# A change to a kernel

A Trainium2 kernel in raw Bass. Each change is traced through the code before it is run; then its result is given, and at the end why.

## The inputs

From the reference program:

~~~python
D_MODEL = 1024
BATCH = 1
SEQ = 256
DEPTH = 2
N_A_LAYERS = DEPTH // 2
N_B_LAYERS = DEPTH - N_A_LAYERS
MLSTM_HEADS = 4
MLSTM_INNER = 2 * D_MODEL
MLSTM_HEAD_DIM = MLSTM_INNER // MLSTM_HEADS
CONV_WIDTH = 4
MLSTM_CHUNK = 128
ATTN_HEADS = 16
ATTN_HEAD_DIM = D_MODEL // ATTN_HEADS
MOBA_BLOCK = 256
MOBA_TOPK = 3
MOBA_QCHUNK = 32
N_EXPERTS = 16
N_GROUPS = 4
EXPERTS_PER_GROUP = N_EXPERTS // N_GROUPS
MOE_TOPK = 2
D_FF_EXPERT = 512
MOE_ROW_BLOCK = 256
DEEPNORM_ALPHA = (2.0 * DEPTH) ** 0.25
DEEPNORM_BETA = (8.0 * DEPTH) ** -0.25
LN_EPS = 1e-5
N_MOD_PER_LAYER = 6
D_FF = 2816
FFN_RESID = 0.5
EPS = 1e-6
GM_WIDTH = 512
GM_GROUPS = 4
GM_GROUP_DIM = GM_WIDTH // GM_GROUPS
GM_CHUNK = 128
MLA_HEADS = 8
MLA_Q_RANK = 384
MLA_KV_RANK = 256
MLA_NOPE = 64
MLA_ROPE = 32
MLA_QK_DIM = MLA_NOPE + MLA_ROPE
MLA_V = 64
MLA_WIDTH = MLA_HEADS * MLA_V
ROPE_THETA = 10000.0
Q_BLOCK = 128
SSD_HEADS = 8
SSD_HEAD_DIM = 64
SSD_INNER = SSD_HEADS * SSD_HEAD_DIM
SSD_GROUPS = 2
def setup_inputs(seed=0):
    out = dict(first_inputs(seed))
    for name, value in second_inputs(seed + 1).items():
        if name != "x":
            out[name + "_2"] = value
    return out
def setup_inputs(seed=0):
    import zlib
    import numpy as np
    out = dict(_drawn_inputs(seed))
    spreads = {}
    factors = {'a_gn_g': 8.0,
     'a_skip': 8.0,
     'gm_v_norm_2': 7.39,
     'mla_q_norm_2': 8.0,
     'mla_kv_norm_2': 5.56,
     'mla_q_gain_2': 8.0,
     'mla_k_gain_2': 8.0,
     'ssd_conv_b_2': 3.019}
    for name, (base, spread) in spreads.items():
        noise = np.random.default_rng([zlib.crc32(name.encode()), seed]).standard_normal(out[name].shape)
        drawn = base * np.exp(spread * noise) if base else spread * noise
        out[name] = __import__('jax').numpy.asarray(drawn.astype(out[name].dtype))
    for name, factor in factors.items():
        out[name] = (out[name] * factor).astype(out[name].dtype)
    return out
~~~

## The kernel

This version passes the check below. Parts that the changes do not touch are left out, as marked.

~~~python
from contextlib import ExitStack
import numpy as np
import concourse.bass as bass
from concourse import mybir
F32 = mybir.dt.float32
F32R = mybir.dt.float32r
I32 = mybir.dt.int32
ALU = mybir.AluOpType
ACT = mybir.ActivationFunctionType
AX = mybir.AxisListType
P = 128
T = 256
TT = T // P
D = 1024
DC = D // P
# ... lines 16 to 20 left out
NH = 4
# ... lines 22 to 29 left out
NE = 16
NGRP = 4
EPG = NE // NGRP
FE = 512
# ... lines 34 to 55 left out
WSLOTS = 4
WCOLS = DC * (512 + SH)
ADA_FIRST = 4
ADA_UNITS = (DEPTH * 6 + 2) * D // 512
ADA_MID = 3 * D * 2 // 512
ADA_IN = [[n for n in range(ADA_FIRST, ADA_MID) if (n - ADA_FIRST) * 8 // (ADA_MID - ADA_FIRST) == i]
          for i in range(8)]
ADA_HEAD = [[ADA_MID, ADA_MID + 1], [ADA_MID + 2, ADA_MID + 3], [ADA_UNITS - 4, ADA_UNITS - 3], []]
ADA_NORM = {"ln00": [ADA_UNITS - 2, ADA_UNITS - 1, ADA_MID + 4, ADA_MID + 5],
            "ln01": [ADA_MID + 6, ADA_MID + 7, ADA_MID + 8, ADA_MID + 9],
            "ln10": [ADA_MID + 10, ADA_MID + 11]}
HB = 128
SLOTS = 64
PAIRS = NE // 2
PAIR_UNITS = 6
# ... lines 71 to 76 stand in the diff
TABLE = [
    [("c", 8), ("b_ada", 112), ("kvn", 4)],
    [("ln_g", 32), ("ln_b", 32), ("conv_w", 64)],
    [("conv_b", 16), ("gn_g", 16), ("skip", 16), ("ffn1", 16), ("mix", 16), ("ffn2", 16), ("gmv", 8), ("ssdn", 8),
     ("qn", 6)],
    [("conv_w2", 64), ("conv_b2", 16)],
]
SOURCES = {"b_ada": "b_ada", "c": "c", "kvn": "mla_kv_norm_2", "ln_g": "ln_g", "ln_b": "ln_b", "conv_w": "a_conv_w",
           "conv_b": "a_conv_b", "gn_g": "a_gn_g", "skip": "a_skip", "ffn1": "ffn1_norm_2", "mix": "mix_norm_2",
           "ffn2": "ffn2_norm_2", "gmv": "gm_v_norm_2", "ssdn": "ssd_norm_2", "qn": "mla_q_norm_2",
           "conv_w2": "ssd_conv_w_2", "conv_b2": "ssd_conv_b_2"}
class Signal:
    def __init__(self, sem):
        self.sem, self.seen = sem, {}
    def upto(self, who, n=1):
        self.seen[who] = self.seen.get(who, 0) + n
        return self.seen[who]
def build(nc, A, out):
    ctx = ExitStack()
    with ctx:
        def sb(name, shape, dt=F32):
            return ctx.enter_context(nc.sbuf_tensor(name, shape, dt))
        def sem(name):
            return ctx.enter_context(nc.semaphore(name))
        wring = sb("wring", [P, WSLOTS, WCOLS])
        with nc.sbuf_tensor("Xt", [P, TT, D], F32) as Xt:
# ... lines 103 to 105 left out
        with nc.sbuf_tensor("H2", [P, DC, T], F32) as H2:
            pass
        x_hi = sb("x_hi", [P, DC, T])
        with nc.sbuf_tensor("ada_parts", [P, DC * T], F32) as ada_parts:
            pass
        x_lo = sb("x_lo", [P, DC, T])
        with nc.sbuf_tensor("SQ", [P, DC, T], F32) as SQ:
# ... lines 113 to 118 left out
        with nc.sbuf_tensor("S_pair", [P, TT, T], F32) as S_pair:
# ... lines 120 to 127 left out
        with nc.sbuf_tensor("expert_half", [P, D * FE // P // 2], F32) as expert_half:
# ... lines 129 to 151 left out
        with nc.sbuf_tensor("arena", [P, 18904], F32) as arena:
# ... lines 153 to 176 left out
        def view(off, *shape, parts=P):
            n = int(np.prod(shape))
            v = arena[0:parts, off:off + n]
# ... lines 180 to 196 left out
        def kvmod(which, k):
            i = DEPTH * 6 * DC + which * DC + k
            return mods[:, i:i + 1]
        w_landed = [sem(f"w_landed{i}") for i in range(WSLOTS)]
        moe_landed = [sem(f"moe_landed{i}") for i in range(MOE_SLOTS)]
        bank_full = [sem(f"bank_full{i}") for i in range(4)]
        bank_drained = [sem(f"bank_drained{i}") for i in range(4)]
        consts_made = sem("consts_made")
        rows_landed = [sem(f"rows_landed{t}") for t in range(len(TABLE))]
        small_landed = sem("small_landed")
        spatial_landed = sem("spatial_landed")
        x_landed = sem("x_landed")
        out_landed = sem("out_landed")
        pool_steps = sem("pool_steps")
        act_steps = sem("act_steps")
# ... lines 212 to 217 stand in the diff
        sum_ready = Signal(sem("sum_ready"))
        centered = Signal(sem("centered"))
        squared = Signal(sem("squared"))
        conv_summed = Signal(sem("conv_summed"))
        conv_ready = Signal(sem("conv_ready"))
        pad_cleared = Signal(sem("pad_cleared"))
        exp_ready = Signal(sem("exp_ready"))
        plus_one = Signal(sem("plus_one"))
        ln_ready = Signal(sem("ln_ready"))
        rows_made = Signal(sem("rows_made"))
        stab_ready = Signal(sem("stab_ready"))
        emt_ready = Signal(sem("emt_ready"))
        dlog_ready = Signal(sem("dlog_ready"))
        wexp_ready = Signal(sem("wexp_ready"))
# ... lines 232 to 300 left out
        N_CONST = 1
        N_SMALL = 14
        uses = {}
        freed = []
        tags = []
        def bank_of(name):
            return bank[uses[name] % 4]
        def full(name):
            k = uses[name]
            return bank_full[k % 4], k // 4 + 1
        def drained(name):
            k = uses[name]
            return bank_drained[k % 4], k // 4 + 1
        def drain_sem(name):
            return bank_drained[uses[name] % 4]
# ... lines 316 to 326 stand in the diff
        def moe_unit_used(l, n):
            p, m = divmod(n, PAIR_UNITS)
            return full(f"moe{l}.{('g', 'u', 'd1')[m // 2]}{p}")
        split = {}
        def raw_tile(phase, q):
            _, tag, k, cols, m = split[phase][1][q]
            if k == 2:
                o = m * 2 * cols
                return wring[:, tags.index(tag) % WSLOTS, o:o + 2 * cols].rearrange("p (k n) -> p k n", k=2)
            return wring[:, tags.index(tag) % WSLOTS, 0:k * cols].rearrange("p (k n) -> p k n", k=k)[:, :, m * P:(m + 1) * P]
        def part_tile(lo, phase, q):
            k, cols = split[phase][1][q][2:4]
            n = cols if k == 2 else P
            w = (wt_w_in if phase == "w_in" else wt_mix if "mix" in phase else wt_merge)[lo]
            return w[:, q % w.shape[1], 0:k * n].rearrange("p (k n) -> p k n", k=k)
        def tile_done(phase, q):
# ... lines 343 to 345 left out
            return full(name)
# ... lines 347 to 439 left out
        def _(pe):
# ... lines 441 to 449 left out
            def weights(tag, wait=True):
                u = len(tags)
                tags.append(tag)
                freed.append(None)
                if wait:
                    pe.wait_ge(w_landed[u % WSLOTS], 48 * (u // WSLOTS + 1))
                return wring[:, u % WSLOTS, :]
            def used_by(name):
                freed[-1] = full(name)
# ... lines 459 to 497 left out
            def split_by(phase, q):
                freed[-1] = wt_lo_ready, split[phase][0] + q + 1
# ... lines 500 to 506 left out
                    last = mm(b[:, 0:T], ones[:, :], src[:, k, :], start=(k == 0), stop=(k == n - 1))
                filled(name, last)
            pe.wait_ge(consts_made, N_CONST)
            def table(t):
                pe.wait_ge(rows_landed[t], 16 * len(TABLE[t]))
                n = sum(m for _, m in TABLE[t])
                b = fill(f"table{t}")
                filled(f"table{t}", nc.tensor.transpose(b[:, 0:n], prow[0:n, t, :], ident[0:n, 0:n]))
            def turn_x():
                pe.wait_ge(x_landed, 16)
                for kk in range(DC // 2):
                    b = fill(f"x{kk}")
                    for k in range(2 * kk, 2 * kk + 2):
                        for i in range(TT):
                            o = (k % 2) * T + i * P
# ... lines 522 to 535 stand in the diff
                for m in range(4):
                    last = nc.tensor.transpose(b[:, m * P:(m + 1) * P], adar[n % 2][:, m * P:(m + 1) * P], ident[:, :])
                filled(f"adaT{n}", last)
            table(0)
            pe.wait_ge(c_ready, 1)
            for n in range(ADA_FIRST):
                ada_unit(n)
                if n > 0:
                    ada_turn(n - 1)
                if n == 1:
                    turn_x()
            ada_turn(ADA_FIRST - 1)
            for t in range(1, len(TABLE)):
                table(t)
            h_ready.upto("pe", DC)
            for n in range(2 * DI // 512):
                weights(f"a_w_in{n}", wait=False)
# ... lines 553 to 587 left out
            for h in range(NH):
# ... lines 589 to 591 left out
                w = weights(f"qk{h}")[:, 0:2 * DHC * DH].rearrange("p (g k n) -> p g k n", g=2, k=DHC)
# ... lines 593 to 600 left out
                used_by(f"k{h}.{DHC - 1}")
# ... lines 602 to 605 left out
                w = weights(f"v{h}")[:, 0:DHC * DH].rearrange("p (k n) -> p k n", k=DHC)
# ... lines 607 to 612 left out
                used_by(f"v{h}.{TT - 1}")
# ... lines 614 to 638 left out
            def head_out(h, first=0, end=DC):
                if first == 0:
                    weights(f"a_w_out{h}")
                    pe.wait_ge(head_ready.sem, head_ready.upto("pe"))
                u = tags.index(f"a_w_out{h}")
                w = wring[:, u % WSLOTS, 0:DHC * D].rearrange("p (k n) -> p k n", k=DHC)
# ... lines 645 to 651 left out
                freed[u] = y0_summed, (DC // 2) * (h + 1)
# ... lines 653 to 660 left out
            def layer_norm(tag):
                units = ADA_NORM.get(tag, [])
                if tag == "ln01":
                    ada_unit(units[0])
                column_sums(f"{tag}.mean", X, DC, sum_ready)
                if tag == "ln00":
                    ada_unit(units[0])
                elif tag == "ln01":
# ... lines 669 to 671 left out
                if tag == "ln00":
                    ada_unit(units[1])
                    ada_turn(units[0])
                elif tag == "ln01":
                    ada_unit(units[2])
                    ada_turn(units[1])
                elif tag == "ln10":
# ... lines 679 to 704 left out
            def swiglu(tag):
# ... lines 706 to 773 left out
                for s in range(STEPS):
                    tags.append(f"{tag}.{s}")
                    freed.append((w_lo_ready[2], d0 + s + 1))
                down_done.upto("base", STEPS)
            def routing(l):
# ... lines 779 to 798 left out
                units = ADA_NORM[f"ln{l}0"]
# ... lines 800 to 816 left out
            def moe(l):
                def gather(q):
                    def tile(k, n, part):
                        b = bank_of(f"moe{l}.xg{q}.{k // 2}")
# ... lines 821 to 826 left out
                    if q == 0:
                        for k in range(DC):
                            if k % 2 == 0:
                                fill(f"moe{l}.xg{q}.{k // 2}")
                            tile(k, 0, tok_hi)
                    for k in range(DC):
                        name = f"moe{l}.xg{q}.{k // 2}"
# ... lines 834 to 843 left out
                def turn_slots(p):
                    pe.wait_ge(gated_ready, PAIRS * l + p + 1)
                    b = fill(f"moe{l}.S{p}")
# ... lines 847 to 852 left out
                    filled(f"moe{l}.S{p}", last)
                pe.wait_ge(tok_split, 2 * TT * (l + 1))
                pe.wait_ge(slots_ready, PAIRS // 2 * l + 1)
# ... lines 856 to 860 left out
                moe_first.append((len(tags), freed[-WSLOTS:]))
                def unit(p, n, k):
                    n += PAIR_UNITS * p
# ... lines 864 to 874 left out
                def scatter(p):
                    for step in ("S", "d0", "d1"):
                        pe.wait_ge(*drained(f"moe{l}.{step}{p}"))
                    for m in range(DC):
                        if p == PAIRS - 1 and m and m % 2 == 0:
                            last.then_inc(part_scattered, 1)
                        for n, part in enumerate((ye_hi, ye_lo)):
                            last = mm(ysum(m), part[:, m * P:(m + 1) * P].bitcast(F32R), S_e[p % 2].bitcast(F32R),
                                      start=(p == n == 0 and m % 2 == 0), stop=(p == PAIRS - 1 and n == 1 and m % 2 == 1),
                                      skip_group_check=True)
                    last.then_inc(scattered, 1)
                for p in range(PAIRS):
                    if p % 2 == 0:
                        for n in range(4):
                            pe.wait_ge(*drained(f"moe{l}.xg{p // 2}.{n}"))
                    x = XG[:, :, (p % 2) * P:(p % 2 + 1) * P]
                    for n, step in enumerate(("g", "u")):
                        w = [unit(p, 2 * n + e, DC) for e in range(2)]
                        halves(f"moe{l}.{step}{p}", x, DC, w, slice(0, FE))
                    if p == PAIRS // 2:
                        pe.wait_ge(flagged, l + 1)
                        flag = pe.value_load(over_flag[0:1, l:l + 1], min_val=0, max_val=1)
                    if p:
                        scatter(p - 1)
                    if p % 2 and p < PAIRS - 1:
                        pe.wait_ge(slots_ready, PAIRS // 2 * l + (p + 1) // 2 + 1)
                        gather((p + 1) // 2)
                    pe.wait_ge(*drained(f"moe{l}.u{p}"))
                    b = fill(f"moe{l}.hT{p}")
                    for c in range(FE // P):
                        last = nc.tensor.transpose(b[:, c * P:(c + 1) * P], hide[:, c * P:(c + 1) * P], ident[:, :])
                    filled(f"moe{l}.hT{p}", last)
                    if p < PAIRS - 1:
                        turn_slots(p + 1)
                    w = [unit(p, 4 + e, FE // P) for e in range(2)]
                    pe.wait_ge(*drained(f"moe{l}.hT{p}"))
                    for n in range(2):
# ... lines 912 to 918 stand in the diff
            def general(l, last_uses):
                for k in last_uses:
                    pe.wait_ge(bank_drained[k % 4], k // 4 + 1)
                for i in range(TT):
                    last = nc.tensor.transpose(bank[0][0:NE, i * P:(i + 1) * P],
                                               gate_o[:, i, :], ident[:, :])
                last.then_inc(over_filled[l], 1)
                for e in range(0, NE, 2):
                    pe.wait_ge(over_moved[l], e // 2 + 1)
                    for o in range(2):
                        last = mm(bank[0][:, o * T:(o + 1) * T], ident[0:NE, e + o:e + o + 1].broadcast_to([NE, P]), gT,
                                  start=True, stop=True)
                    last.then_inc(over_filled[l], 1)
                w = [wring[:, n, 0:DC * HB].rearrange("p (k n) -> p k n", k=DC) for n in range(2)]
                with pe.Fori(0, NE * (FE // HB)) as i:
# ... lines 934 to 940 left out
                    for m in range(DC):
                        last = mm(ysum(m), wring[:, 2, m * P:(m + 1) * P], hid_o, start=False, stop=False,
                                  skip_group_check=True)
                    last.then_inc(over_down[l], 1)
            def attention(tag, heads, q_of, k_of, v_of, before=None, after=None):
# ... lines 946 to 958 left out
                def values(h):
                    pe.wait_ge(*drained(f"{tag}.p{h}"))
                    b = fill(f"{tag}.o{h}") if h % 2 == 0 else bank_of(f"{tag}.o{h - 1}")
                    r = 64 * (h % 2)
                    mm(b[r:r + 64, 0:T], v_of(h, 0), PTs[h % 2][:, 0, :], start=True, stop=False)
                    last = mm(b[r:r + 64, P:T], v_of(h, 1), PTs[h % 2][:, 1, P:T], start=False, stop=True)
                    if h % 2:
                        filled(f"{tag}.o{h - 1}", last)
                for it in range(heads + 3):
# ... lines 968 to 971 left out
                    if it >= 3:
                        values(it - 3)
                    if after:
                        after(it)
            def moba():
                for n in range(2):
                    w = weights(f"bv{n}")[:, 0:DC * 512].rearrange("p (k n) -> p k n", k=DC)
# ... lines 979 to 986 left out
                    used_by(f"bv{n}.{TT - 1}")
                    if n == 0:
                        ada_unit(ADA_NORM["ln01"][3])
                    ada_turn(ADA_NORM["ln01"][2 + n])
                unit = {}
                for n in range(2):
                    for name in ("bk", "bq", "bo"):
                        unit[f"{name}{n}"] = len(tags)
                        tags.append(f"{name}{n}")
                        freed.append(None)
                def landed(tag, k, cols):
                    u = unit[tag]
                    pe.wait_ge(w_landed[u % WSLOTS], 48 * (u // WSLOTS + 1))
                    return wring[:, u % WSLOTS, 0:k * cols].rearrange("p (k n) -> p k n", k=k)
                def project(m):
                    n, c = divmod(m, 4)
                    for name, src, fresh in (("bk", H2, None), ("bq", H, h_ready if m == 0 else None)):
                        w = landed(f"{name}{n}", DC, 512)
                        product(f"{name}{m}", w[:, :, c * P:(c + 1) * P], src, fresh)
                        if c == 3:
                            freed[unit[f"{name}{n}"]] = full(f"{name}{m}")
                def out_sum(c):
# ... lines 1009 to 1015 left out
                    if c % 4 == 3:
                        freed[unit[f"bo{c // 4}"]] = y1_summed, (DC // 2) * (c + 1)
# ... lines 1018 to 1035 left out
            layer_norm("ln00")
            routing(0)
            moe(0)
            layer_norm("ln01")
            moba()
            layer_norm("ln10")
            routing(1)
            moe(1)
            layer_norm("ln11")
            for l in range(DEPTH):
# ... lines 1046 to 1051 left out
                def unit(tag, k, n):
                    return weights(t + tag)[:, 0:k * n].rearrange("p (k n) -> p k n", k=k)
# ... lines 1054 to 1059 left out
                weights(f"{t}cq", wait=False)
# ... lines 1061 to 1068 left out
                used_by(f"{t}kr1")
                weights(f"{t}xbc0", wait=False)
# ... lines 1071 to 1088 left out
                used_by(f"{t}dt")
# ... lines 1090 to 1094 left out
                used_by(f"{t}q1.1")
# ... lines 1096 to 1100 left out
                used_by(f"{t}kv1.1")
# ... lines 1102 to 1106 left out
                weights(f"{t}u", wait=False)
# ... lines 1108 to 1113 left out
                used_by(f"{t}v1")
# ... lines 1115 to 1123 left out
                weights(f"{t}z", wait=False)
# ... lines 1125 to 1175 left out
                for n in range(NB):
                    for hf in range(2):
                        weights(f"{t}g{n}.{hf}", wait=False)
# ... lines 1179 to 1182 left out
                    weights(f"{t}br{n}", wait=False)
# ... lines 1184 to 1188 left out
                for hf in range(2):
                    weights(f"{t}o{hf}", wait=False)
# ... lines 1191 to 1199 left out
        def _(act):
            f = nc.scalar.activation
            def evac(name, dst, src=None, func=ACT.Copy, last=True, **kw):
                act.wait_ge(*full(name))
# ... lines 1204 to 1206 left out
            for t, rows in enumerate(TABLE):
                r = 0
                for name, n in rows:
                    act.dma_start(prow[r:r + n, t, :], A[SOURCES[name]].flatten().rearrange("(r p) -> r p", p=P)) \
                        .then_inc(rows_landed[t], 16)
                    r += n
                if t == 0:
                    act.dma_start(xin, A["x"][0].rearrange("(i p) d -> p i d", p=P)).then_inc(x_landed, 16)
# ... lines 1215 to 1218 left out
            def ada(n):
                evac(f"ada{n}", adar[n % 2], bank_of(f"ada{n}")[:, :])
            for n in range(ADA_FIRST):
                ada(n)
# ... lines 1223 to 1225 left out
            def high(phase, q):
# ... lines 1227 to 1229 left out
                u = tags.index(tiles[q][1])
                act.wait_ge(w_landed[u % WSLOTS], 48 * (u // WSLOTS + 1))
# ... lines 1232 to 1241 left out
            for n in range(2 * DIC):
# ... lines 1243 to 1249 left out
                if n % 4 == 3:
                    for a in ADA_IN[n // 4]:
                        ada(a)
# ... lines 1253 to 1262 left out
            for h in range(NH):
                for a in ADA_HEAD[h][0:1]:
                    ada(a)
# ... lines 1266 to 1271 left out
                if h == 0:
                    ada(ADA_HEAD[h][1])
# ... lines 1274 to 1276 left out
                else:
# ... lines 1278 to 1280 left out
                    for a in ADA_HEAD[h][1:2]:
                        ada(a)
# ... lines 1283 to 1303 left out
            def layer_norm(tag, outs):
                units = ADA_NORM.get(tag, [])
                if tag == "ln01":
                    ada(units[0])
                squares(centered)
                if tag == "ln00":
                    ada(units[0])
                elif tag == "ln01":
                    ada_turned(units[0], 0)
                    ada(units[1])
# ... lines 1314 to 1322 left out
                if tag == "ln00":
                    ada(units[1])
                    ada_turned(units[0], 0)
                elif tag == "ln01":
                    ada(units[2])
                    ada_turned(units[1], 1)
                elif tag == "ln10":
                    ada(units[0])
# ... lines 1331 to 1341 left out
            def routing(l):
# ... lines 1343 to 1349 left out
                units = ADA_NORM[f"ln{l}0"]
                if l == 0:
                    ada_turned(units[1], 1)
                    ada(units[2])
                    ada(units[3])
                    ada_turned(units[2], 2)
                    ada_turned(units[3], 3)
                else:
                    ada_turned(units[0], 0)
                    ada(units[1])
                    ada_turned(units[1], 1)
            def moe(l):
                def gathered(q):
                    for n in range(4):
                        name = f"moe{l}.xg{q}.{n}"
                        evac(name, XG[:, 2 * n:2 * n + 2, :].rearrange("p k s -> p (k s)"), bank_of(name)[:, :])
                gathered(0)
                for p in range(PAIRS):
                    evac(f"moe{l}.g{p}", sge, bank_of(f"moe{l}.g{p}")[:, :], ACT.Silu)
                    if p == PAIRS // 2:
                        act.wait_ge(flagged, l + 1)
                        flag = act.value_load(over_flag[0:1, l:l + 1], min_val=0, max_val=1)
                    if p % 2 and p < PAIRS - 1:
                        gathered((p + 1) // 2)
                    evac(f"moe{l}.hT{p}", hidT.rearrange("p k s -> p (k s)"), bank_of(f"moe{l}.hT{p}")[:, :])
                    for n in range(2):
                        name = f"moe{l}.d{n}{p}"
                        act.wait_ge(*full(name))
                        f(ye_hi[:, n * 512:(n + 1) * 512].bitcast(F32R), bank_of(name)[:, :], ACT.Copy).then_inc(ye_ready, 1)
                with act.If(flag > 0):
                    act.wait_ge(over_filled[l], 1)
                    f(gT, bank[0][0:NE, 0:T], ACT.Copy).then_inc(over_moved[l], 1)
                    for e in range(0, NE, 2):
                        act.wait_ge(over_filled[l], e // 2 + 2)
                        f(gbc[:, e:e + 2, :].rearrange("p a t -> p (a t)"), bank[0][:, :], ACT.Copy) \
                            .then_inc(over_moved[l], 1)
                    with act.Fori(0, NE) as e:
                        for n in range(FE // HB):
                            act.wait_ge(over_up[l], e * (FE // HB) + n + 1)
                            f(sg_o, bank[1][:, 0:T], ACT.Silu).then_inc(over_silu[l], 1)
            def swiglu(tag, n, gain, l, phase, ahead=False):
                k0, d0, u0 = uses[f"{tag}.0"], n * STEPS, tags.index(f"{tag}.0")
                def high(i, j, part):
                    u = u0 + j
                    act.wait_ge(w_landed[u % WSLOTS], i * 48 + 48 * (u // WSLOTS + 1))
                    f(w_hi[:, j % 2, part, :].bitcast(F32R), wring[:, u % WSLOTS, part * DC * HB:(part + 1) * DC * HB],
# ... lines 1396 to 1420 left out
                for kk in range(0 if tag == "f10" else DC // 2):
                    act.wait_ge(*full(f"{tag}.x{kk}"))
# ... lines 1423 to 1456 left out
            layer_norm("ln00", [(H, h_ready)])
            routing(0)
            moe(0)
# ... lines 1460 to 1463 left out
            layer_norm("ln01", [(H2, h2_ready), (H, h_ready)])
            for n in range(2):
                for i in range(TT):
                    evac(f"bv{n}.{i}", va[:, i, n * 512:(n + 1) * 512], bank_of(f"bv{n}.{i}")[:, :])
                if n == 0:
                    ada(ADA_NORM["ln01"][3])
                ada_turned(ADA_NORM["ln01"][2 + n], 2 + n)
# ... lines 1471 to 1477 left out
            layer_norm("ln10", [(H, h_ready)])
            routing(1)
            moe(1)
# ... lines 1481 to 1487 left out
            for l in range(DEPTH):
# ... lines 1489 to 1577 left out
                for h in range(SH):
                    act.wait_ge(*full(f"{t}ss{h}"))
# ... lines 1580 to 1593 left out
                for n in range(NB):
                    for m in range(DC):
# ... lines 1596 to 1598 left out
                        if m == 0:
# ... lines 1600 to 1606 left out
                            if n:
                                act.wait_ge(*full(f"{t}br{n - 1}.{DC - 1}"))
# ... lines 1609 to 1620 left out
        def _(dve):
# ... lines 1622 to 1634 left out
            def table(t):
                n = sum(m for _, m in TABLE[t])
                dve.wait_ge(*full(f"table{t}"))
                moved(f"table{t}", v.tensor_copy(pcol[:, t, 0:n], bank_of(f"table{t}")[:, 0:n]))
            table(0)
            def ada(n):
                dve.wait_ge(*full(f"adaT{n}"))
                src = bank_of(f"adaT{n}")[:, :].rearrange("p (m g c) -> p m g c", m=4, g=4)[:, :, :, 0]
                moved(f"adaT{n}", v.tensor_reduce(mods[:, 4 * n:4 * n + 4], src, AX.X, ALU.add))
# ... lines 1644 to 1657 left out
            for n in range(ADA_FIRST):
                if n == 1:
                    for kk in range(DC // 2):
                        dve.wait_ge(*full(f"x{kk}"))
                        moved(f"x{kk}", v.tensor_copy(X[:, 2 * kk:2 * kk + 2, :],
                                                      bank_of(f"x{kk}")[:, :].rearrange("p (a t) -> p a t", a=2)))
                ada(n)
# ... lines 1665 to 1699 left out
            for n in range(2 * DIC // 4):
# ... lines 1701 to 1705 left out
                for a in ADA_IN[n]:
                    if a > ADA_FIRST:
                        ada(a - 1)
            ada(ADA_MID - 1)
# ... lines 1710 to 1734 left out
            def mlstm_num(h):
                dve.wait_ge(*full(f"den{h}"))
# ... lines 1737 to 1742 left out
                for a in range(2):
                    name = f"num{h}.{a}"
                    dve.wait_ge(*full(name))
# ... lines 1746 to 1750 left out
                dve.wait_ge(*full(f"gmean{h}"))
# ... lines 1752 to 1769 left out
            for h in range(NH):
                for a in ADA_HEAD[h][0:1]:
                    ada(a)
# ... lines 1773 to 1777 left out
                for i in range(TT):
                    dve.wait_ge(*full(f"v{h}.{i}"))
                    moved(f"v{h}.{i}", v.tensor_copy(vm(h, i), bank_of(f"v{h}.{i}")[:, :]))
                for a in ADA_HEAD[h][1:2]:
                    ada(a)
                if h > 0:
                    mlstm_scaled(h - 1)
                dve.wait_ge(*full(f"mbc{h}"))
# ... lines 1786 to 1789 left out
                dve.wait_ge(*full(f"mS{h}"))
# ... lines 1791 to 1799 left out
            def layer_norm(tag, layer, s, outs=(), between=None):
# ... lines 1801 to 1814 left out
                for m in range(DC):
# ... lines 1816 to 1821 left out
                    else:
                        dve.wait_ge(scattered, PAIRS * (layer + 1))
                    stt(X[:, m, :], ysum(m), mod(layer, s, 2, m), X[:, m, :], ALU.mult, ALU.add) \
                        .then_inc(sum_ready.sem, 1)
                dve.wait_ge(*full(f"{tag}.mean"))
# ... lines 1827 to 1864 left out
            def routing(l):
# ... lines 1866 to 1869 left out
                dve.wait_ge(*full(f"logits{l}"))
                moved(f"logits{l}", v.tensor_copy(nrm[0:NE, 1, :], bank_of(f"logits{l}")[0:NE, 0:T]))
                dve.wait_ge(*full(f"logT{l}"))
# ... lines 1873 to 1907 left out
                dve.wait_ge(*full(f"rank{l}"))
# ... lines 1909 to 1916 left out
            def weigh_slots(l, p):
                dve.wait_ge(slots_ready, PAIRS // 2 * l + p // 2 + 1)
                tt(slot_g, slots4[:, :, 2 * (p % 2):2 * (p % 2) + 2, :], by_slots(gate_t, 2 * p, 2), ALU.mult) \
                    .then_inc(gated_ready, 1)
            def moe(l, later):
# ... lines 1922 to 1929 left out
                dve.wait_ge(*full(f"over{l}"))
# ... lines 1931 to 1933 left out
                def turned(p):
                    name = f"moe{l}.S{p}"
                    dve.wait_ge(*full(name))
# ... lines 1937 to 1939 left out
                for p in range(PAIRS):
                    if p == PAIRS // 2:
                        dve.wait_ge(flagged, l + 1)
                        flag = dve.value_load(over_flag[0:1, l:l + 1], min_val=0, max_val=1)
                    if p < PAIRS - 1:
                        dve.wait_ge(*full(f"moe{l}.S{p}"))
# ... lines 1946 to 1950 left out
                    dve.wait_ge(*drained(f"moe{l}.S{p}"))
                    dve.wait_ge(*drained(f"moe{l}.g{p}"))
                    dve.wait_ge(*full(f"moe{l}.u{p}"))
                    moved(f"moe{l}.u{p}",
                          stt(hide.rearrange("p (k c) -> p c k", k=FE // P),
                              bank_of(f"moe{l}.u{p}")[:, :].rearrange("p (c k) -> p c k", k=FE // P), slot_gate[p % 2],
                              sge.rearrange("p (c k) -> p c k", k=FE // P), ALU.mult, ALU.mult))
                    if p < PAIRS - 1:
                        turned(p + 1)
                    for n in range(2):
                        name = f"moe{l}.d{n}{p}"
                        dve.wait_ge(ye_ready, 2 * PAIRS * l + 2 * p + n + 1)
# ... lines 1963 to 1975 left out
            def swiglu(tag, n, gain, l, ahead):
                k0, d0, u0 = uses[f"{tag}.0"], n * STEPS, tags.index(f"{tag}.0")
                def low(i, j, part):
                    dve.wait_ge(w_hi_ready[part], i * BODY + (d0 + j + 1))
                    tt(w_lo[:, j % 2, part, :].bitcast(F32R),
                       wring[:, (u0 + j) % WSLOTS, part * DC * HB:(part + 1) * DC * HB], w_hi[:, j % 2, part, :],
# ... lines 1982 to 2042 left out
            def attention(tag, heads, score):
# ... lines 2044 to 2046 left out
                def scores(h):
                    name, c, S = f"{tag}.s{h}", 64 + 8 * (h % 2), Ss[h % 2]
                    dve.wait_ge(*full(name))
# ... lines 2050 to 2088 left out
            residual = layer_norm("ln00", 0, 0, [(H, *modulation(0, 1), h_ready)])
            routing(0)
            def norm_ada(tag):
                units = ADA_NORM[tag]
# ... lines 2093 to 2098 left out
            def later():
                residual()
                norm_ada("ln00")
                rotary_angles()
            moe(0, later)
            kv_shift = DEPTH * 6 * DC
            layer_norm("ln01", 0, 1, [(H2, kv_shift, kv_shift + DC, h2_ready), (H, *modulation(1, 0), h_ready)])()
            attention("moba", AH, lambda h, dst, b, i, n: stt(dst, alibi[:, i, 0:n], 2.0 ** (-8.0 * (h + 1) / AH), b,
                                                              ALU.mult, ALU.add))
            norm_ada("ln01")
            residual = layer_norm("ln10", 1, 0, [(H, *modulation(1, 1), h_ready)])
            routing(1)
            def later():
                residual()
                norm_ada("ln10")
            moe(1, later)
# ... lines 2115 to 2130 left out
            for l in range(DEPTH):
# ... lines 2132 to 2134 left out
                for k in range(DC):
                    kk, a = divmod(k, 2)
                    name = f"mx{l}.x{kk}"
                    dve.wait_ge(*full(name))
# ... lines 2139 to 2165 left out
                dve.wait_ge(*full(f"{t}dt"))
# ... lines 2167 to 2176 left out
                for n, src in enumerate((Qt, Kt)):
                    ss = sm[:, 96 + 16 * n:112 + 16 * n]
                    if n:
                        dve.wait_ge(*full(f"{t}wT"))
# ... lines 2181 to 2210 left out
                for g in range(GMG):
                    dve.wait_ge(*full(f"{t}sp{g}"))
# ... lines 2213 to 2219 left out
                for i in range(TT):
                    dve.wait_ge(*full(f"{t}xs{i}"))
# ... lines 2222 to 2224 left out
                for g in range(SG):
                    dve.wait_ge(*full(f"{t}cb{g}"))
# ... lines 2227 to 2231 left out
                def output(c):
                    name = f"{t}y{2 * c}"
                    dve.wait_ge(*full(name))
# ... lines 2235 to 2254 left out
                for n in range(NB):
# ... lines 2256 to 2262 left out
                    for m in range(DC):
                        name, gate = f"{t}br{n}.{m}", sig[n % 2][:, m, :]
                        dve.wait_ge(*full(name))
# ... lines 2266 to 2292 left out
        def _(sp):
            nxt = [0]
            arena_left = [((head_ready.sem, NH), (head_ready.sem, NH), (y0_summed, NH * (DC // 2)), (y0_summed, NH * (DC // 2))),
                          (full("moba.o14"), full("moba.o14"), (y1_summed, DC * (DC // 2)), (y1_summed, DC * (DC // 2)))]
            def slot_free(u):
                if u >= WSLOTS:
                    sp.wait_ge(*freed[u - WSLOTS])
            def load(tag, *pieces):
                u = nxt[0]
                nxt[0] += 1
                assert tags[u] == tag, (tags[u], tag)
                slot_free(u)
                o = 0
                for n, (src, k) in enumerate(pieces):
                    cols = src.shape[1]
                    inc = 48 - 16 * (len(pieces) - 1) if n == 0 else 16
                    sp.dma_start(wring[:, u % WSLOTS, o:o + k * cols].rearrange("p (k n) -> p k n", k=k),
                                 src.rearrange("(k p) n -> p k n", p=P)).then_inc(w_landed[u % WSLOTS], inc)
                    o += k * cols
            def ada(n):
                load(f"ada{n}", (A["w_ada"][:, n * 512:(n + 1) * 512], DC))
            def swiglu(tag, sources):
                u0, d0 = nxt[0], freed[nxt[0]][1] - 1
                assert tags[u0] == f"{tag}.0"
                def step(i, j):
                    u = (u0 + j) % WSLOTS
                    wg, wu, wd = sources(i, j)
                    o = DC * HB
                    for n, src in enumerate((wg, wu)):
                        sp.dma_start(wring[:, u, n * o:(n + 1) * o].rearrange("p (k n) -> p k n", k=DC), src) \
                            .then_inc(w_landed[u], 16)
                    sp.dma_start(wring[:, u, 2 * o:2 * o + D], wd).then_inc(w_landed[u], 16)
                turns, rest = swiglu_turns(STEPS)
                for j in range(BODY):
                    slot_free(u0 + j)
                    step(0, j)
                with sp.Fori(1, turns) as i:
                    for j in range(BODY):
                        sp.wait_ge(w_lo_ready[2], i * BODY + (d0 + j + 1 - BODY))
                        step(i, j)
                for j in range(rest):
# ... lines 2334 to 2341 stand in the diff
                    if p == PAIRS // 2:
                        sp.wait_ge(flagged, l + 1)
# ... lines 2344 to 2355 stand in the diff
                        parts = moe_slot(l, n)
                        k = src.shape[2] // len(parts)
                        for i, part in enumerate(parts):
                            sp.dma_start(part.rearrange("p (k n) -> p k n", k=k),
                                         src[:, e:e + 1, i * k:(i + 1) * k, :].rearrange("p e k n -> p (e k) n")) \
                                .then_inc(moe_landed[n % MOE_SLOTS], 16)
                with sp.If(flag > 0):
                    sp.wait_ge(*moe_unit_used(l, PAIRS * PAIR_UNITS - 1))
                    blocks = FE // HB
                    def block(one, n):
                        for g, src in enumerate(mats_over[0:2]):
                            sp.dma_start(wring[:, g, 0:DC * HB].rearrange("p (k n) -> p k n", k=DC),
                                         src[:, one, :, n * HB:(n + 1) * HB].rearrange("p e k n -> p (e k) n")) \
                                .then_inc(over_landed[l], 16)
                        sp.dma_start(wring[:, 2, 0:D].rearrange("p (k n) -> p k n", k=1),
                                     mats_over[2][:, one, n:n + 1, :].rearrange("p e k n -> p (e k) n")) \
                            .then_inc(over_landed[l], 16)
                    for n in range(blocks):
                        if n:
                            sp.wait_ge(over_down[l], n)
                        block(slice(0, 1), n)
                    with sp.Fori(1, NE) as e:
                        for n in range(blocks):
                            sp.wait_ge(over_down[l], e * blocks + n)
                            block(bass.ds(e, 1), n)
                    sp.wait_ge(over_down[l], NE * blocks)
# ... lines 2382 to 2389 left out
            for n in range(ADA_FIRST):
                ada(n)
            for n in range(2 * DI // 512):
                load(f"a_w_in{n}", (A["a_w_in"][0][:, n * 512:(n + 1) * 512], DC))
                for a in ADA_IN[n]:
                    ada(a)
            with nc.allow_non_contiguous_dma(reason="small tables"):
                sp.wait_ge(x_lo_ready.sem, DC)
                for g in range(2):
                    sp.dma_start(wif[:, :, 32 * g:32 * g + NH],
                                 A["a_w_if"][0][:, g * NH:(g + 1) * NH].rearrange("(k p) n -> p k n", p=P)) \
                        .then_inc(small_landed, 16)
                sp.dma_start(bif[:, :], A["a_b_if"].rearrange("o (g h) -> h (o g)", h=NH)).then_inc(small_landed, 16)
                sp.dma_start(wr[:, :, :], A["moe_w_router"].rearrange("(k p) n -> p k n", p=P)).then_inc(small_landed, 16)
                sp.dma_start(brb[:, :], A["moe_b_router"].partition_broadcast(P)).then_inc(small_landed, 16)
                sp.dma_start(posi[:, :], A["positions_2"].rearrange("o (i p) -> p (o i)", p=P)).then_inc(small_landed, 16)
                sp.dma_start(dtb[:, :, :], A["ssd_dt_bias_2"].partition_broadcast(P)).then_inc(small_landed, 16)
                sp.dma_start(alb[:, :, :], A["ssd_a_log_2"].partition_broadcast(P)).then_inc(small_landed, 16)
                sp.dma_start(gainb[:, 0, :, :], A["mla_q_gain_2"].partition_broadcast(P)).then_inc(small_landed, 16)
                sp.dma_start(gainb[:, 1, :, :], A["mla_k_gain_2"].partition_broadcast(P)).then_inc(small_landed, 16)
                for l in range(DEPTH):
                    for o in range(2):
                        sp.dma_start(dsk[o * SHD:(o + 1) * SHD, l, :],
                                      A["ssd_d_2"][l].rearrange("(c o) -> o c", o=2)[o].partition_broadcast(SHD)) \
                            .then_inc(small_landed, 16)
            for h in range(NH):
                for a in ADA_HEAD[h][0:1]:
                    ada(a)
                load(f"qk{h}", (A["a_wq"][0, h], DHC), (A["a_wk"][0, h], DHC))
                for a in ADA_HEAD[h][1:2]:
                    ada(a)
# ... lines 2421 to 2443 stand in the diff
                    sp.wait_ge(*moe_unit_used(1, PAIRS * PAIR_UNITS - 1))
                    with nc.allow_non_contiguous_dma(reason="small tables"):
                        sp.dma_start(gmw[:, :, :, :], A["gm_w_s_2"].rearrange("l g t s -> t l g s")).then_inc(spatial_landed, 16)
                        sp.dma_start(bsb[:, :, :, :], A["gm_b_s_2"].partition_broadcast(P)).then_inc(spatial_landed, 16)
                t, w = f"m{l}.", A["w_in_2"][l]
                for tag, o, n in (("cq", O_CQ, QR), ("ckv", O_CKV, KVR + ROPE), ("xbc0", O_XBC, 512),
                                  ("xbc1", O_XBC + 512, 512 + SH)):
                    load(t + tag, (w[:, o:o + n], DC))
                load(t + "uq", (A["mla_w_uq_2"][l], QR // P))
                load(t + "ukv", (A["mla_w_ukv_2"][l], KVR // P))
                for tag, o in (("u", O_U), ("v", O_V), ("z", O_Z)):
                    load(t + tag, (w[:, o:o + 512], DC))
                for n in range(NB):
                    for hf in range(2):
                        o = O_G + n * D + hf * 512
                        load(f"{t}g{n}.{hf}", (w[:, o:o + 512], DC))
                    load(f"{t}br{n}", (A["w_branch_2"][l, n], 4))
                for hf in range(2):
                    load(f"{t}o{hf}", (A["w_out_2"][l][:, hf * 512:(hf + 1) * 512], DC))
                swiglu(f"f2{l}", ffn(A["ffn2_w_in_2"][l], A["ffn2_w_out_2"][l]))
            assert nxt[0] == len(tags)
# ... lines 2465 to 2511 left out
_INS = ['x', 'c', 'w_ada', 'b_ada', 'ln_g', 'ln_b', 'a_w_in', 'a_conv_w', 'a_conv_b', 'a_wq', 'a_wk', 'a_wv', 'a_w_if',
# ... lines 2513 to 2532 left out
~~~

## The check

Each version is built for the chip and then run in the instruction-level simulator with its race detector on. The run must end, and the outputs must be finite and agree with the reference within bounds. A version can fail by a data race, a semaphore race, a deadlock, NaN or inf, wrong values, a read of memory that it has not written, or a refusal by the build. The simulator fills memory that was never written with NaN and refuses most reads of bytes that still belong to an earlier tile. The race detector takes semaphore waits and drains, with what follows from them, as order. Queue order serves between TensorE's matmuls and transposes, except in the row-tile case below; on another engine it does not order a compute instruction's write after an earlier compute instruction's read, whatever the distance. It also counts as data races, when nothing orders them, two engines on one PSUM bank and 32-partition quadrant, reads included; two matmuls from different row tiles of one tiling mode into one bank and quadrant; and two Pool instructions in which different Q7 cores both read or both write the same 16 partitions, the cores being counted from each operand's start partition. A wait on an engine's compute instruction covers its earlier compute instructions. Most reads of SBUF or PSUM bytes last written under another tensor's name are refused, padding included.

## Change 1, to the kernel above

~~~diff
--- before.py
+++ after.py
@@ -71,6 +71,7 @@
 MOE_SLOTS = 8
 MOE_EXTRA = (10496, 14592, 6400)
 MOE_SPLIT = 3584
+MOE_AHEAD = MOE_SLOTS - WSLOTS
 BODY = 4
 STEPS = FF // HB
 WBUFS = 3
@@ -212,6 +213,7 @@
         dve_steps = sem("dve_steps")
         consts_derived = sem("consts_derived")
         c_ready = sem("c_ready")
+        ada_landed = [sem(f"ada_landed{i}") for i in range(4)]
         h_ready = Signal(sem("h_ready"))
         h2_ready = Signal(sem("h2_ready"))
         x_ready = Signal(sem("x_ready"))
@@ -316,11 +318,14 @@
         moe_first = []
         def moe_slot(l, n):
             j, size = n % MOE_SLOTS, D * FE // P
-            if j < WSLOTS:
-                return (wring[:, (moe_first[l][0] + j) % WSLOTS, 0:size],)
-            if j - WSLOTS < len(MOE_EXTRA):
-                return (arena[:, MOE_EXTRA[j - WSLOTS]:MOE_EXTRA[j - WSLOTS] + size],)
-            return arena[:, MOE_SPLIT:MOE_SPLIT + size // 2], expert_half[:, :]
+            if j < len(MOE_EXTRA):
+                return (arena[:, MOE_EXTRA[j]:MOE_EXTRA[j] + size],)
+            if j < MOE_AHEAD:
+                return arena[:, MOE_SPLIT:MOE_SPLIT + size // 2], expert_half[:, :]
+            return (wring[:, (moe_first[l][0] + j - MOE_AHEAD) % WSLOTS, 0:size],)
+        def ada_place(i):
+            o = MOE_EXTRA[i % len(MOE_EXTRA)]
+            return arena[:, o:o + DC * 512]
         def moe_unit_landed(l, n):
             j = n % MOE_SLOTS
             return moe_landed[j], 16 * len(moe_slot(l, n)) * (l * len(range(j, PAIRS * PAIR_UNITS, MOE_SLOTS)) + n // MOE_SLOTS + 1)
@@ -522,14 +527,22 @@
                             last = nc.tensor.transpose(b[:, o:o + P], xin[:, i, k * P:(k + 1) * P], ident[:, :])
                     filled(f"x{kk}", last)
             def ada_unit(n):
-                w = weights(f"ada{n}")[:, 0:DC * 512].rearrange("p (k n) -> p k n", k=DC)
+                extra = n in ADA_NORM["ln01"]
+                if extra:
+                    i = ADA_NORM["ln01"].index(n)
+                    pe.wait_ge(ada_landed[i], 16)
+                    w = ada_place(i)
+                else:
+                    w = weights(f"ada{n}")[:, 0:DC * 512]
+                w = w.rearrange("p (k n) -> p k n", k=DC)
                 b = fill(f"ada{n}")
                 for k in range(DC):
                     g = 32 * (k % 4)
                     last = mm(b[g:g + 32, :], cT[:, k:k + 1].broadcast_to([P, 32]), w[:, k, :], start=(k < 4), stop=(k >= DC - 4),
                               skip_group_check=True)
                 filled(f"ada{n}", last)
-                used_by(f"ada{n}")
+                if not extra:
+                    used_by(f"ada{n}")
             def ada_turn(n):
                 pe.wait_ge(*drained(f"ada{n}"))
                 b = fill(f"adaT{n}")
@@ -912,7 +925,7 @@
                         halves(f"moe{l}.d{n}{p}", hidT, FE // P, w, slice(n * 512, (n + 1) * 512))
                 scatter(PAIRS - 1)
                 for j in range(WSLOTS):
-                    freed[j - WSLOTS] = moe_unit_used(l, range(j, PAIRS * PAIR_UNITS, MOE_SLOTS)[-1])
+                    freed[j - WSLOTS] = moe_unit_used(l, range(MOE_AHEAD + j, PAIRS * PAIR_UNITS, MOE_SLOTS)[-1])
                 last_uses = sorted(uses.values())[-4:]
                 with pe.If(flag > 0):
                     general(l, last_uses)
@@ -2334,8 +2347,8 @@
                     sp.wait_ge(w_lo_ready[2], turns * BODY + d0 + j + 1 - BODY)
                     step(turns, j)
                 nxt[0] += STEPS
-            def moe(l):
-                assert nxt[0] == moe_first[l][0]
+            def moe(l, units):
+                assert nxt[0] + sum(len(u) for u in units.values()) == moe_first[l][0]
                 mats = [A[f"moe_w_{name}"][l].rearrange("e (p k) n -> p e k n", p=P) for name in ("gate", "up", "down")]
                 mats_over = [A[f"moe_w_{name}"][l].rearrange("e (k p) n -> p e k n", p=P) for name in ("gate", "up", "down")]
                 for p in range(PAIRS):
@@ -2344,12 +2357,12 @@
                         flag = sp.value_load(over_flag[0:1, l:l + 1], min_val=0, max_val=1)
                     for m in range(PAIR_UNITS):
                         n = PAIR_UNITS * p + m
-                        if n < MOE_SLOTS:
-                            n = (n + WSLOTS) % MOE_SLOTS
-                        if n < WSLOTS:
-                            sp.wait_ge(*moe_first[l][1][n])
+                        for a in units.get(n, []):
+                            ada(a)
+                        if n < MOE_AHEAD:
+                            sp.wait_ge(*arena_left[l][n])
                         elif n < MOE_SLOTS:
-                            sp.wait_ge(*arena_left[l][n - WSLOTS])
+                            sp.wait_ge(*moe_first[l][1][n - MOE_AHEAD])
                         else:
                             sp.wait_ge(*moe_unit_used(l, n - MOE_SLOTS))
                         src, e = mats[n % PAIR_UNITS // 2], 2 * (n // PAIR_UNITS) + n % 2
@@ -2421,23 +2434,24 @@
                 load(f"v{h}", (A["a_wv"][0, h], DHC))
             for h in range(NH):
                 load(f"a_w_out{h}", (A["a_w_out"][0][h * DH:(h + 1) * DH, :], DHC))
-            for a in ADA_NORM["ln00"]:
-                ada(a)
-            moe(0)
-            for a in ADA_NORM["ln01"][0:3]:
-                ada(a)
+            moe(0, {0: ADA_NORM["ln00"][0:2], 2: ADA_NORM["ln00"][2:4]})
+            def ada_extra(i):
+                a = ADA_NORM["ln01"][i]
+                sp.dma_start(ada_place(i).rearrange("p (k n) -> p k n", k=DC),
+                             A["w_ada"][:, a * 512:(a + 1) * 512].rearrange("(k p) n -> p k n", p=P)).then_inc(ada_landed[i], 16)
+            for i in range(3):
+                sp.wait_ge(*moe_unit_used(0, PAIRS * PAIR_UNITS - MOE_SLOTS + i))
+                ada_extra(i)
             for n in range(2):
                 load(f"bv{n}", (A["b_w_kv"][:, D + n * 512:D + (n + 1) * 512], DC))
-                if n == 0:
-                    ada(ADA_NORM["ln01"][3])
+            sp.wait_ge(*full(f"ada{ADA_NORM['ln01'][0]}"))
+            ada_extra(3)
             for n in range(2):
                 cols = slice(n * 512, (n + 1) * 512)
                 load(f"bk{n}", (A["b_w_kv"][:, cols], DC))
                 load(f"bq{n}", (A["b_wq"][0][:, cols], DC))
                 load(f"bo{n}", (A["b_wo"][0][cols, :], 4))
-            for a in ADA_NORM["ln10"]:
-                ada(a)
-            moe(1)
+            moe(1, {0: ADA_NORM["ln10"]})
             for l in range(DEPTH):
                 swiglu(f"f1{l}", ffn(A["ffn1_w_in_2"][l], A["ffn1_w_out_2"][l]))
                 if l == 0:
~~~

### Trace

1. The hunks, in the diff's order.
 - `MOE_AHEAD = MOE_SLOTS - WSLOTS` = 4.
 - Four new semaphores, `ada_landed`.
 - `moe_slot`: j 0-2 go to `MOE_EXTRA`, j 3 to the split slot, j 4-7 to `wring`. `ada_place(i)` is arena at `MOE_EXTRA[i % 3]`.
 - `ada_unit`: the ln01 units read the arena after `ada_landed[i]` and take no tag.
 - PE `moe`: `freed` for the last four tags points to unit 44+j.
 - SP `moe(l, units)`: loads ada units inside the loop; n<4 waits `arena_left`, n 4-7 wait `moe_first`.
 - SP main: ln00 and ln10 units move into `moe`; ln01 units come by `ada_extra`.

2. Sizes. A slot is 1024*512/128 = 4096 floats, and `DC * 512` is also 4096. Places are 10496-14592, 14592-18688 and 6400-10496, all within the 18904 floats of `arena` and disjoint from the split half at 3584-5632. The view `"p (k n) -> p k n"` with k=8 gives n=512, which matches both DMA source and matmul operand. Arena is SBUF F32 like `wring`, so the operand is legal for TensorE, and the tensor name stays `arena`.

3. Unit numbers. `ADA_UNITS` = 28 and `ADA_MID` = 12, so ln00 = 26, 27, 16, 17; ln01 = 18-21; ln10 = 22, 23; the heads take 12-15, 24 and 25. No other call meets the `extra` branch.

4. Does the slot renumbering keep landing counts right? PAIRS*PAIR_UNITS = 48, six units per j. `moe_unit_landed` uses `len(moe_slot(l, n))`: 16 per unit, and 32 for j=3, whose two parts each increment by 16. First unit of j=3 in layer 0: 32; in layer 1: 32*(6+0+1) = 224. The count follows the new mapping.

5. Tags against loads. Let M be `moe_first[0][0]`. ln00's four units are tags M-4..M-1. SP enters with nxt = M-4, and M-4+4 = M satisfies the assert. The units load at n=0 (two) and n=2 (two), in PE order. Their slot waits are `freed[M-8..M-5]`, the `a_w_out` entries: `y0_summed` 4, 8, 12, 16. The overwrite in PE `moe` touches M-4..M-1 only, and the slice `freed[-WSLOTS:]` was copied before it.

6. Ring after moe(0). `freed[M-4+j]` becomes unit 44+j. Slot (M+j)%4 holds units with n%8 = 4+j, whose last is 44+j. So bv0 waits u7, bv1 u7, bk0 and bq0 d1 7. bo0 is tag M+4 and waits bv0's entry. An unguarded `used_by` in an extra unit would have spoiled `freed[-1]`; `if not extra:` prevents that. Four tags vanish on both sides, so the `w_landed` thresholds still agree, the expert loads of `moe` never incrementing `w_landed`.

7. moe(1). The last tags are bk0, bq0, bo0, bk1, bq1, bo1, ada22, ada23. SP enters M1-2 and the dictionary adds 2, so the assert holds. ada22 waits bo0's `y1_summed` 16; ada23 waits bk1. `moe_first[1][1]` is bq1, bo1, ada22, ada23, matching slots for n=4..7.

8. Can SP hang in the new order? In moe(0), it loads ada26/27, waits `head_ready` 4 for n=0,1, loads ada16/17, waits `y0_summed` 16 for n=2,3, then the four ada fulls. PE needs 26/27 in ln00 and 16/17 by routing; heads and output projections need none of them. At n=8 SP waits unit 0 (g0), whose data came at n=0. Middle trip n=20: unit 12, used by g2. Last n=47: unit 39. No cycle appears.

9. Does the earlier write to arena slots 0 and 1 lose a wait? The old code loaded ada16/17 first, which put `y0_summed` 16 before the arena; now n=0 and n=1 follow only `y0_summed` 8 and `head_ready` 4. `arena_left[0]` names `head_ready` for exactly 10496-18688 and `y0_summed` for the other two slots, which fits PE reading head outputs from the latter. The printed waits for `head_ready` gate `head_out`, after the head's own work. The views over these bytes are left out, so full coverage by `head_ready` cannot be read off; nothing printed contradicts it.

10. Extras 0-2. SP waits `moe_unit_used(0, 40 + i)`: 40 and 41 are d1 of pair 6, 42 is g of pair 7. These are the last units of j=0,1,2, and `ada_place(i)` is those same bytes. The bank_full increment sits on the finished matmul, so the WAR is closed. If the overflow branch runs, SP leaves it only after `over_down` NE*blocks.

11. Extra 3. It overwrites place 0 after `full("ada18")`, the last matmul reading extra 0. Could SP block? bv0 and bv1 need only units 44 and 45, and ada18 needs `ada_landed[0]`. PE meets ada21 after bv0, and the DMA is issued before bk0. Each `ada_landed[i]` gets one increment of 16 and one wait of 16, in line with the Trainium skill's DMA page: only the full 16 means all data has landed.

12. Does moba write the arena while extra 3 lives there? ACT writes `va` on `full(bv0.i)`, before PE reads ada21. If `va` lay in 10496-14592, that write and the DMA would be unordered. The offset of `va` is left out. `arena_left[1]` makes the two high slots wait for moba.o14, so moba data may lie there; keys and queries would be written only after `bk`/`bq` products, which follow ada21 on PE, and so are ordered. A `va` in the second place would also be ordered, since PE reads ada19 before bv0. Pool's use of these bytes (`alibi`, if there) is left out too. The suspicion stays open on unseen offsets and is not a shown fault.

13. Reuse by moe(1): place 0 to 2 are written after moba.o14 or `y1_summed` 32, both later than ada21 on PE. PSUM use is unchanged: `fill(f"ada{n}")` and `filled` run in the same order, so ACT and DVE waits keep their values. The arena's final moe units are now 40-43, earlier than the old 44-47, so a later wait on unit 47 for their bytes covers more than needed.

14. Weighing. Every printed count, tag and wait closes. The riskiest access is extra 3's DMA into 10496-14592 during the `bv` products; its older reader is closed by `sp.wait_ge(*full(f"ada{ADA_NORM['ln01'][0]}"))`, while its neighbours in moba rest on unseen views. The second risk is the `head_ready` wait now acting alone. Should either fail, a data race would be met first. The forecast is a pass.

Verdict before the run: it passes the check (chance of passing: 67 in 100).

### Result

The version passed the check. It also gave the right result on a Trainium2 chip.

## Why change 1 passed

A near version failed with a semaphore race:

~~~text
SemaphoreRace: PE (I-2900) waits for semaphore $134 ada_landed >= 16, which can be met by SP (I-18564) (incremented it to 16) and also by SP (I-18568) (incremented it to 48): on hardware the wait may pass after either.
~~~

From that version to this one:

~~~diff
--- before.py
+++ after.py
@@ -214,5 +214,5 @@
         consts_derived = sem("consts_derived")
         c_ready = sem("c_ready")
-        ada_landed = sem("ada_landed")
+        ada_landed = [sem(f"ada_landed{i}") for i in range(4)]
         h_ready = Signal(sem("h_ready"))
         h2_ready = Signal(sem("h2_ready"))
@@ -531,5 +531,5 @@
                 if extra:
                     i = ADA_NORM["ln01"].index(n)
-                    pe.wait_ge(ada_landed, 16 * (i + 1))
+                    pe.wait_ge(ada_landed[i], 16)
                     w = ada_place(i)
                 else:
@@ -2439,5 +2439,5 @@
                 a = ADA_NORM["ln01"][i]
                 sp.dma_start(ada_place(i).rearrange("p (k n) -> p k n", k=DC),
-                             A["w_ada"][:, a * 512:(a + 1) * 512].rearrange("(k p) n -> p k n", p=P)).then_inc(ada_landed, 16)
+                             A["w_ada"][:, a * 512:(a + 1) * 512].rearrange("(k p) n -> p k n", p=P)).then_inc(ada_landed[i], 16)
             for i in range(3):
                 sp.wait_ge(*moe_unit_used(0, PAIRS * PAIR_UNITS - MOE_SLOTS + i))
~~~

The easiest place to break is the landing signal for the four `ada_extra` loads. SP issues extras 0, 1 and 2 after `moe_unit_used` waits for units 40, 41 and 42, of which the first two are the same wait (d1 of pair 6), and nothing waits for one load to land before the next is issued, so all three can be in flight together.

`ada_landed = [sem(f"ada_landed{i}") for i in range(4)]` gives each load its own semaphore, with one increment of 16 and one `pe.wait_ge(ada_landed[i], 16)`. No other load can satisfy that wait.

The near version put all four increments on one `ada_landed` and waited for `16 * (i + 1)`. The message shows PE's wait for 16 met either by I-18564, which brought it to 16, or by I-18568, which brought it to 48. Those are likely extras 0 and 2. PE could then multiply with bytes of `ada_place(0)` that had not landed.

The message says that the wait may pass after either, and the rule behind it stands in the Trainium skill's DMA page: completion is not FIFO per issuing engine, and loads in flight that are waited for one by one need one semaphore each.

The other new hazard, extra 3 overwriting extra 0's bytes, is held by the wait on `full(f"ada{ADA_NORM['ln01'][0]}")`, since that matmul was the reader.

The trace in hindsight. The forecast was right. Step 11 decided it: one increment of 16 and one wait of 16 per `ada_landed[i]`. It did not say that extras 0 to 2 are in flight together, which is why sharing fails.

Step 14 is false in "the `head_ready` wait now acting alone": ada27's slot wait, `y0_summed` 8, also precedes n=0, as step 9 says.

Step 12's "before PE reads ada21" has no printed line behind it: ACT's copy into `va` may run beside that read. Steps 9 and 12 rested on left-out views. The pass means the detector found no conflict over those bytes in that run; the unseen offsets remain unread.

To carry over. When loads move to a private buffer and off a ring's semaphores, check whether two of them can be in flight at once. If so, a load that a wait does not count needs a different completion semaphore from those it counts and may be in flight with, because a cumulative count on one does not say which load landed.
